# A change to a kernel

A Trainium2 kernel in raw Bass for eight cores. Each change is traced through the code before it is run; then its result is given, and at the end why.

## The inputs

From the reference program:

~~~python
D_MODEL = 1024
BATCH = 4
SEQ = 8192
DEPTH = 1
ATTN_HEADS = 8
HEAD_DIM = 64
ATTN_QK_WIDTH = ATTN_HEADS * 2 * HEAD_DIM
ATTN_V_WIDTH = ATTN_HEADS * 2 * HEAD_DIM
ATTN_WIDTH = ATTN_V_WIDTH
CONV_WIDTH = D_MODEL
CONV_K = 3
N_BRANCHES = 2
NUM_BUCKETS = 32
MAX_DISTANCE = 128
Q_BLOCK = 128
DEEPNORM_ALPHA = (2.0 * DEPTH) ** 0.25
DEEPNORM_BETA = (8.0 * DEPTH) ** -0.25
LN_EPS = 1e-5
RMS_EPS = 1e-5
NEG_INF = -1e30
IN_WIDTHS = [ATTN_QK_WIDTH, ATTN_QK_WIDTH, ATTN_V_WIDTH, ATTN_WIDTH,
             CONV_WIDTH, CONV_WIDTH, CONV_WIDTH, CONV_WIDTH]
IN_SPLITS = [int(s) for s in np.cumsum(IN_WIDTHS)[:-1]]
IN_TOTAL = int(sum(IN_WIDTHS))
kernel_name = "hybrid_diffattn_shortconv_gated_merge"
def setup_inputs(seed: int = 0) -> dict:
    key = jax.random.key(seed)
    ks = jax.random.split(key, 24)
    f32 = jnp.float32
    d = D_MODEL
    x = jax.random.normal(ks[0], (BATCH, SEQ, d), f32)
    c = jax.random.normal(ks[1], (BATCH, d), f32)
    w_ada = jax.random.normal(ks[2], (DEPTH, d, 3 * d), f32) * (d ** -0.5) * 0.1
    b_ada = jax.random.normal(ks[3], (DEPTH, 3 * d), f32) * 0.02
    col_scale = [1.0, 1.0, DEEPNORM_BETA, 1.0, 1.0, 1.0, DEEPNORM_BETA, 1.0]
    pieces = [jax.random.normal(kk, (DEPTH, d, wdt), f32) * (d ** -0.5) * sc
              for kk, wdt, sc in zip(jax.random.split(ks[4], len(IN_WIDTHS)), IN_WIDTHS, col_scale)]
    w_in = jnp.concatenate(pieces, axis=-1)
    lambda_q1 = jax.random.normal(ks[5], (DEPTH, HEAD_DIM), f32) * 0.1
    lambda_k1 = jax.random.normal(ks[6], (DEPTH, HEAD_DIM), f32) * 0.1
    lambda_q2 = jax.random.normal(ks[7], (DEPTH, HEAD_DIM), f32) * 0.1
    lambda_k2 = jax.random.normal(ks[8], (DEPTH, HEAD_DIM), f32) * 0.1
    subln_gain = 1.0 + 0.02 * jax.random.normal(ks[9], (DEPTH, 2 * HEAD_DIM), f32)
    rel_bias = jax.random.normal(ks[10], (NUM_BUCKETS, ATTN_HEADS), f32) * 0.3
    conv_w = jax.random.normal(ks[11], (DEPTH, CONV_K, CONV_WIDTH), f32) * (CONV_K ** -0.5)
    w_branch = jax.random.normal(ks[12], (DEPTH, N_BRANCHES, ATTN_WIDTH, d), f32) * (ATTN_WIDTH ** -0.5) * DEEPNORM_BETA
    w_gate = jax.random.normal(ks[13], (DEPTH, d, N_BRANCHES * d), f32) * (d ** -0.5)
    b_gate = jax.random.normal(ks[14], (DEPTH, N_BRANCHES * d), f32) * 0.1
    w_out = jax.random.normal(ks[15], (DEPTH, d, d), f32) * (d ** -0.5) * DEEPNORM_BETA
    ln_gain = 1.0 + 0.02 * jax.random.normal(ks[16], (DEPTH, d), f32)
    ln_bias = 0.02 * jax.random.normal(ks[17], (DEPTH, d), f32)
    return {"x": x, "c": c, "w_ada": w_ada, "b_ada": b_ada, "w_in": w_in,
            "lambda_q1": lambda_q1, "lambda_k1": lambda_k1, "lambda_q2": lambda_q2, "lambda_k2": lambda_k2,
            "subln_gain": subln_gain, "rel_bias": rel_bias, "conv_w": conv_w, "w_branch": w_branch,
            "w_gate": w_gate, "b_gate": b_gate, "w_out": w_out, "ln_gain": ln_gain, "ln_bias": ln_bias}
~~~

## The kernel

This version passes the check below. Parts that the changes do not touch are left out, as marked.

~~~python
import math
from contextlib import ExitStack
import numpy as np
import concourse.bass as bass
import concourse.mybir as mybir
from concourse.bass_utils import run_bass_kernel_spmd
F32 = mybir.dt.float32
BF16 = mybir.dt.bfloat16
ALU = mybir.AluOpType
AF = mybir.ActivationFunctionType
AX = mybir.AxisListType
D = 1024
S = 8192
NCORES = 8
LN_EPS = 1e-5
RMS_EPS = 1e-5
LAMBDA_INIT = 0.8 - 0.6 * math.exp(0.0)
ALPHA = 2.0 ** 0.25
NF = 512
class _Op:
    __slots__ = ("eng", "fn", "dma", "deps", "need", "sem", "val", "prev", "idx", "phase")
class Sched:
    NP = 12
    def __init__(self, nc, es):
# ... lines 25 to 36 left out
        self.phase = 0
    def add(self, eng, fn, reads=(), writes=(), dma=False):
        op = _Op()
        op.eng, op.fn, op.dma = eng, fn, dma
        op.need, op.sem, op.val, op.prev = False, None, None, 0
        op.idx = self.n
        op.phase = self.phase
        self.n += 1
        cand = []
        wset = set(writes)
        for k in reads:
            if k in wset:
                continue
            w = self.lastw.get(k)
            if w is not None:
                cand.append(w)
        for k in wset:
            w = self.lastw.get(k)
            if w is not None:
                cand.append(w)
            cand.extend(self.readers.get(k, ()))
        latest = {}
        deps = []
        seen = set()
        for d in cand:
            if id(d) in seen:
                continue
            seen.add(id(d))
            if d.dma:
                deps.append(d)
                continue
            if d.eng == "pe" and eng == "pe" and not dma:
                continue
            if d.phase != self.phase:
                continue
            cur = latest.get(d.eng)
            if cur is None or d.idx > cur.idx:
                latest[d.eng] = d
        for d in latest.values():
            d.need = True
            deps.append(d)
        op.deps = deps
        for k in wset:
            self.lastw[k] = op
            self.readers[k] = []
        for k in reads:
            if k not in wset:
                self.readers.setdefault(k, []).append(op)
        self.ops.append(op)
        return op
    def dma(self, eng, out, in_, reads=(), writes=()):
        return self.add(eng, lambda e: e.dma_start(out=out, in_=in_), reads, writes, dma=True)
    def _pool(self, q):
        if q not in self.dpool:
            self.dpool[q] = [self.es.enter_context(self.nc.semaphore(f"d_{q}_{i}")) for i in range(self.NP)]
            self.dval[q] = [0] * self.NP
            self.dcnt[q] = 0
        return self.dpool[q]
    def run(self, name):
        nc = self.nc
        ops, self.ops = self.ops, []
        for op in ops:
# ... lines 99 to 107 left out
            elif op.need:
                if op.eng not in self.sem:
                    self.sem[op.eng] = self.es.enter_context(nc.semaphore(f"s_{op.eng}"))
# ... lines 111 to 118 left out
        def mk(e):
            def body(eng):
                waited = sched.waited.setdefault(e, {})
                for op in by.get(e, ()):
                    w = {}
# ... lines 124 to 133 left out
                    for k, (sem, val) in w.items():
                        if waited.get(k, 0) < val:
                            eng.wait_ge(sem, val)
                            waited[k] = val
# ... lines 138 to 142 left out
                if e in sched.dpool:
                    for slot, sem in enumerate(sched.dpool[e]):
                        v = sched.dval[e][slot]
                        k = id(sem)
                        if v > 0 and waited.get(k, 0) < v:
                            eng.wait_ge(sem, v)
                            waited[k] = v
# ... lines 150 to 156 left out
        self.phase += 1
def MM(out, lhsT, rhs, start=True, stop=True):
    return lambda e: e.matmul(out, lhsT, rhs, start=start, stop=stop)
def TR(out, in_, idn):
    return lambda e: e.transpose(out, in_, idn)
def ACTV(out, in_, func, bias=None, scale=None):
    kw = {}
    if bias is not None:
        kw["bias"] = bias
    if scale is not None:
        kw["scale"] = scale
    return lambda e: e.activation(out, in_, func, **kw)
def TT(out, in0, in1, op):
    return lambda e: e.tensor_tensor(out, in0, in1, op)
def TS(out, in0, s1, s2, op0, op1=None):
    if op1 is None:
        return lambda e: e.tensor_scalar(out, in0, s1, None, op0)
    return lambda e: e.tensor_scalar(out, in0, s1, s2, op0, op1)
def STT(out, in0, scalar, in1, op0, op1):
    return lambda e: e.scalar_tensor_tensor(out, in0, scalar, in1, op0, op1)
def CP(out, in_):
    return lambda e: e.tensor_copy(out, in_)
def MSET(out, v):
    return lambda e: e.memset(out, v)
def build_nc():
    nc = bass.Bass("TRN2", target_bir_lowering=False)
    def din(name, shape, dt=F32):
        return nc.dram_tensor(name, list(shape), dt, kind="ExternalInput").ap()
# ... lines 185 to 207 left out
    out = nc.dram_tensor("out", [4096, D], F32, kind="ExternalOutput").ap()
    skind = "Internal"
    kT_scr = nc.dram_tensor("kT_scr", [8, 128, S], BF16, kind=skind).ap()
    v_scr = nc.dram_tensor("v_scr", [8, 128, 64, 128], BF16, kind=skind).ap()
    qT_scr = nc.dram_tensor("qT_scr", [8, 128, 4096], BF16, kind=skind).ap()
    uT_scr = nc.dram_tensor("uT_scr", [8, 128, 8, 512], BF16, kind=skind).ap()
    o_scr = nc.dram_tensor("o_scr", [8, 128, 8, 512], BF16, kind=skind).ap()
    ya_scr = nc.dram_tensor("ya_scr", [8, 128, 8, 512], BF16, kind=skind).ap()
    yc_scr = nc.dram_tensor("yc_scr", [8, 128, 8, 512], BF16, kind=skind).ap()
    fp_scr_t = nc.dram_tensor("fp_scr", [8, NF], F32, kind=skind)
    fp_scr = fp_scr_t.ap()
    with ExitStack() as es:
        sc = Sched(nc, es)
        def sb(name, shape, dt=F32):
            return es.enter_context(nc.sbuf_tensor(name, list(shape), dt))
        PS = [es.enter_context(nc.psum_tensor(f"ps{i}", [128, 1024], F32)) for i in range(4)]
        PSB = [p.bitcast(BF16) for p in PS]
        def bk(i, h=None):
            if h is None:
                return [("ps", i, 0), ("ps", i, 1)]
            return [("ps", i, h)]
        def pv(b, n=512):
            return PS[b[0]][:, b[1] * 512: b[1] * 512 + n]
        psrot = [0]
        def next_bank():
            i = psrot[0] % 8
            psrot[0] += 1
            return (i // 2, i % 2)
        ident_f = sb("ident_f", [128, 128])
        ident = sb("ident", [128, 128], BF16)
        ones_bf = sb("ones_bf", [128, 128], BF16)
        ones_f = sb("ones_f", [128, 128])
# ... lines 240 to 245 left out
        neglam = sb("neglam", [128, 1])
        gain08 = sb("gain08", [128, 1])
        uTh = sb("uTh", [128, 8, 128], BF16)
        hmask = sb("hmask", [128, 128])
        TPb = sb("TPb", [128, 8, 2, 64], BF16)
        convw = sb("convw", [128, 8, 3])
        bgate = sb("bgate", [128, 16])
        with ExitStack() as p0:
            def sb0(name, shape, dt=F32):
                return p0.enter_context(nc.sbuf_tensor(name, list(shape), dt))
# ... lines 256 to 314 left out
            sc.add("dve", TT(G1[:], PS[1][:], bag[:], ALU.add), reads=["bag"], writes=bk(1) + ["G1"])
            sc.add("dve", TS(G1[:], G1[:], 1.0, None, ALU.add), writes=["G1"])
            sc.add("pe", MM(PS[2][0:8, 0:NF], rba[:, :], aug[:, :]), reads=["rba0", "rba1", "aug"], writes=bk(2, 0))
            sc.add("act", ACTV(fps[:], PS[2][0:8, 0:NF], AF.Exp, bias=nrb[:, 0:1]), reads=["nrb"],
                   writes=bk(2, 0) + ["fps"])
            sc.dma("sp", fp_scr, fps[:], reads=["fps"], writes=["fp_scr"])
            for hf in range(2):
                for dl in range(2):
                    sc.dma("sp", TPf[64 * hf:64 * hf + 64, :, dl, :],
                           bass.AP(fp_scr_t, hf * 256 + 128 * (1 - dl), [[1, 64], [NF, 8], [1, 64]]),
                           reads=["fp_scr"], writes=[("TPf", hf, dl)])
            sc.add("dve", CP(TPb[:], TPf[:]), reads=[("TPf", hf, dl) for hf in range(2) for dl in range(2)],
                   writes=["TPb"])
            sc.run("p0")
        def load_weight_bf16(dst, dst_key, src_cols, ncols, stg, stg_key, slot_ctr, colblk=256):
            for c0 in range(0, ncols, colblk):
                s = slot_ctr[0] % 2
                slot_ctr[0] += 1
                src = src_cols(c0, c0 + colblk).rearrange("(k p) c -> p k c", p=128)
                sc.dma("sp", stg[s][:, :, 0:colblk], src, writes=[(stg_key, s)])
                if s == 0:
                    sc.add("act", ACTV(dst[:, :, c0:c0 + colblk], stg[s][:, :, 0:colblk], AF.Copy),
                           reads=[(stg_key, s)], writes=[(dst_key, c0 // colblk)])
                else:
                    sc.add("dve", CP(dst[:, :, c0:c0 + colblk], stg[s][:, :, 0:colblk]),
                           reads=[(stg_key, s)], writes=[(dst_key, c0 // colblk)])
        def wkeys(dst_key, c0, c1, colblk=256):
            return [(dst_key, i) for i in range(c0 // colblk, (c1 - 1) // colblk + 1)]
        ev = [0]
        def evac(out_ap, in_ap, reads, writes, scale=None, bias=None):
            ev[0] += 1
            if ev[0] % 2 == 0:
# ... lines 347 to 359 left out
        with ExitStack() as pa:
            def sba(name, shape, dt=F32):
                return pa.enter_context(nc.sbuf_tensor(name, list(shape), dt))
# ... lines 363 to 381 left out
            def ld_x(src_rows, s):
                sc.dma("sp", xt[s][:], src_rows.rearrange("(a p) d -> p a d", p=128), writes=[("xt", s)])
# ... lines 384 to 398 left out
            def ln_uT(s):
                for dmc in range(8):
                    b = next_bank()
                    for a in range(4):
                        sc.add("pe", TR(PSB[b[0]][:, b[1] * 1024 + a * 128: b[1] * 1024 + (a + 1) * 128],
                                        xn[s][:, a, dmc * 128:(dmc + 1) * 128], ident[:]),
                               reads=[("xn", s, a), "ident"], writes=bk(*b))
                    evac(uT[s][:, dmc, :], PSB[b[0]][:, b[1] * 1024: b[1] * 1024 + 512],
                         reads=["scale1", "modc"], writes=bk(*b) + [("uT", s, dmc)],
                         scale=scale1[:, dmc:dmc + 1], bias=modc[:, dmc:dmc + 1])
            def proj_fm(w, wkey, src, src_key, dst, dst_key, scale=None):
                for m in range(8):
                    pump_wa(1)
                    b = next_bank()
                    for k in range(8):
                        sc.add("pe", MM(pv(b), w[:, k, m * 128:(m + 1) * 128], src[:, k, :],
                                        start=(k == 0), stop=(k == 7)),
                               reads=[src_key + (k,)] + wkeys(wkey, m * 128, (m + 1) * 128), writes=bk(*b))
                    evac(dst[:, m, :], pv(b), reads=[], writes=bk(*b) + [dst_key + (m,)], scale=scale)
# ... lines 418 to 489 left out
            for dmc in range(8):
# ... lines 491 to 494 left out
                evac(uTh[:, dmc, :], PSB[b[0]][:, b[1] * 1024: b[1] * 1024 + 128], reads=["scale1", "modc"],
                     writes=bk(*b) + [("uTh", dmc)], scale=scale1[:, dmc:dmc + 1], bias=modc[:, dmc:dmc + 1])
            sc.run("pA")
        with ExitStack() as pb:
            def sbb(name, shape, dt=F32):
                return pb.enter_context(nc.sbuf_tensor(name, list(shape), dt))
            KT = [sbb(f"KT{i}", [128, S], BF16) for i in range(2)]
            VT = [sbb(f"VT{i}", [128, 64, 128], BF16) for i in range(2)]
            QT = [sbb(f"QT{i}", [128, 4096], BF16) for i in range(2)]
            NPB = 5
            PB = [sbb(f"PB{i}", [128, 1024], BF16) for i in range(NPB)]
            OE = [sbb(f"OE{i}", [128, 1024]) for i in range(2)]
            LE = [sbb(f"LE{i}", [128, 1024]) for i in range(2)]
            OS = [sbb(f"OS{i}", [128, 512]) for i in range(2)]
            SQ = [sbb(f"SQ{i}", [128, 512]) for i in range(2)]
            MS = sbb("MS", [128, 512])
            LL = [sbb(f"LL{i}", [128, 512]) for i in range(2)]
            ON = [sbb(f"ON{i}", [128, 512], BF16) for i in range(2)]
            lneps = sbb("lneps", [128, 1])
            sc.add("dve", MSET(lneps[:], -0.5 * math.log(RMS_EPS)), writes=["lneps"])
            pbc = [0]
            onc = [0]
            qst = [0, 0]
            lpend = []
            NQS = 3
            QS = [sbb(f"QS{i}", [128, 1024], BF16) for i in range(NQS)]
            def load_head(h):
                hs = h % 2
                sc.dma("sp", KT[hs][:], kT_scr[h], reads=[("kT_scr", t) for t in range(16)], writes=[("KT", hs)])
                sc.dma("sp", VT[hs][:], v_scr[h], reads=[("v_scr", t, a) for t in range(16) for a in range(4)],
                       writes=[("VT", hs)])
                sc.dma("sp", QT[hs][:], qT_scr[h], reads=[("qT_scr", j) for j in range(8)], writes=[("QT", hs)])
            items = []
            fifo = []
            cc = 0
            for h in range(8):
                for j in range(8):
                    e = cc % 2
                    cc += 1
                    for kb in range(8 * j + 8):
                        items.append(("u", h, j, kb, e))
                        while fifo and fifo[0][0] <= len(items):
                            items.append(fifo.pop(0)[1])
                    for n_, nm in ((2, "le"), (4, "g1"), (6, "g2"), (8, "g3"), (10, "p1"), (12, "p2"), (14, "p3"),
                                   (16, "p4"), (18, "p5"), (22, "f3"), (24, "f4"), (26, "f5"), (28, "f6")):
                        fifo.append((len(items) + n_, (nm, h, j, e)))
                    fifo.sort(key=lambda t_: t_[0])
            for f_ in fifo:
                items.append(f_[1])
                items.append(("nop",))
                items.append(("nop",))
            slot_of = {}
            kcnt = 0
            for i_, it_ in enumerate(items):
                if it_[0] in ("u", "f3"):
                    slot_of[i_] = kcnt % 2
                    kcnt += 1
            def col0(j, kb):
                return max(0, kb - 8 * j) * 64
            def m2(t):
                return t[:].rearrange("p (m n) -> p m n", m=2)
            def stage1(idx):
                it = items[idx]
                s = slot_of.get(idx, 0)
                if it[0] == "u":
                    _, h, j, kb, e = it
                    hs = h % 2
                    c0 = col0(j, kb)
                    qs = slice(j * 512 + c0, (j + 1) * 512)
                    ks = slice(kb * 128, (kb + 1) * 128)
                    sc.add("pe", MM(PS[s][:, c0:512], KT[hs][0:64, ks], QT[hs][0:64, qs]),
                           reads=[("KT", hs), ("QT", hs)], writes=bk(s, 0))
                    sc.add("pe", MM(PS[s][:, 512 + c0:1024], KT[hs][64:128, ks], QT[hs][64:128, qs]),
                           reads=[("KT", hs), ("QT", hs)], writes=bk(s, 1))
                elif it[0] == "f3":
                    e = it[3]
                    sc.add("pe", MM(PS[s][:, 0:512], ones_f[:], SQ[e][:]), reads=[("SQ", e), "ones_f"], writes=bk(s, 0))
            ust = {}
            def stage2a(idx):
                it = items[idx]
                s = slot_of.get(idx, 0)
                if it[0] == "f3":
                    e = it[3]
                    sc.add("dve", TS(MS[:], PS[s][:, 0:512], 1.0 / 128.0, RMS_EPS, ALU.mult, ALU.add),
                           reads=[], writes=bk(s, 0) + ["MS"])
                    return
                if it[0] != "u":
                    return
                _, h, j, kb, e = it
                hs = h % 2
                if j == 4 and kb == 0 and h + 1 < 8:
                    load_head(h + 1)
                p = pbc[0] % NPB
                pbc[0] += 1
                ust[idx] = p
                pk = [("PB", p)]
                c0 = col0(j, kb)
                P3 = m2(PB[p])
                sc.add("act", ACTV(P3[:, :, c0:512], m2(PS[s])[:, :, c0:512], AF.Exp), reads=[], writes=bk(s) + pk)
                d0 = 0 if kb >= 8 * j else 1
                nd = 2 - d0 if kb < 8 * j + 7 else 1
                if kb >= 8 * j - 1:
                    band = P3[:, :, c0:c0 + 64 * nd].rearrange("p m (d x) -> p m d x", x=64)
                    tab = bass.AP(TPb, h * 128 + d0 * 64 + 63, [[1024, 128], [0, 2], [64, nd], [-1, 64]])
                    sc.add("dve", TT(band, band, tab, ALU.mult), reads=["TPb"], writes=pk)
            def stage2b(idx):
                it = items[idx]
                s = slot_of.get(idx, 0)
                if it[0] == "g1":
                    e = it[3]
                    sc.add("dve", TT(LL[e][:], LE[e][:, 0:512], LE[e][:, 512:1024], ALU.mult),
                           reads=[("LE", e)], writes=[("LL", e)])
                    return
                if it[0] in ("g2", "g3"):
                    e = it[3]
                    cs_ = slice(0, 256) if it[0] == "g2" else slice(256, 512)
                    sc.add("dve", (lambda o_: lambda en: en.reciprocal(o_, o_))(LL[e][:, cs_]), reads=[], writes=[("LL", e)])
                    return
                if it[0] == "p1":
                    e = it[3]
                    sc.add("dve", TT(OE[e][:, 0:512], OE[e][:, 0:512], LE[e][:, 512:1024], ALU.mult),
                           reads=[("LE", e)], writes=[("OE", e)])
                    return
                if it[0] == "p2":
                    e = it[3]
                    sc.add("dve", TT(OE[e][:, 512:1024], OE[e][:, 512:1024], LE[e][:, 0:512], ALU.mult),
                           reads=[("LE", e)], writes=[("OE", e)])
                    return
                if it[0] == "p3":
                    e = it[3]
                    sc.add("dve", TT(OS[e][:], OE[e][:, 0:512], OE[e][:, 512:1024], ALU.add),
                           reads=[("OE", e)], writes=[("OS", e)])
                    return
                if it[0] == "p4":
                    e = it[3]
                    sc.add("dve", TT(OS[e][:], OS[e][:], LL[e][:], ALU.mult), reads=[("LL", e)], writes=[("OS", e)])
                    return
                if it[0] == "p5":
                    e = it[3]
                    sc.add("dve", TT(SQ[e][:], OS[e][:], OS[e][:], ALU.mult), reads=[("OS", e)], writes=[("SQ", e)])
                    return
                if it[0] == "nop":
                    return
                if it[0] == "le":
                    e = it[3]
                    sc.add("act", ACTV(LE[e][:], PS[3][:], AF.Copy), reads=[], writes=bk(3) + [("LE", e)])
                    return
                if it[0] == "f3":
                    return
                if it[0] == "f4":
                    sc.add("act", ACTV(MS[:], MS[:], AF.Ln), reads=[], writes=["MS"])
                    return
                if it[0] == "f5":
                    sc.add("act", ACTV(MS[:], MS[:], AF.Exp, scale=-0.5), reads=[], writes=["MS"])
                    return
                if it[0] == "f6":
                    _, h, j, e = it
                    o = onc[0] % 2
                    onc[0] += 1
                    sc.add("dve", STT(ON[o][:], OS[e][:], gain08[:, 0:1], MS[:], ALU.mult, ALU.mult),
                           reads=[("OS", e), "MS", "gain08"], writes=[("ON", o)])
                    sc.dma("sp", o_scr[j][:, h, :], ON[o][:], reads=[("ON", o)], writes=[("o_scr", j, h)])
                    return
                _, h, j, kb, e = it
                hs = h % 2
                nkb = 8 * j + 8
                p = ust.pop(idx)
                pk = [("PB", p)]
                st, sp_ = (kb == 0), (kb == nkb - 1)
                c0 = col0(j, kb)
                for m in range(2):
                    sc.add("pe", MM(PS[2][:, m * 512 + c0:(m + 1) * 512], VT[hs][:, kb, :],
                                    PB[p][:, m * 512 + c0:(m + 1) * 512], start=st, stop=sp_),
                           reads=pk + [("VT", hs)], writes=bk(2, m))
                gpos, gfirst = kb % 4, (kb < 4)
                g0 = col0(j, kb - gpos)
                if gpos == 0:
                    qst[0] = p
                    qst[1] += 1
                q = qst[1] % NQS
                def emit_L(q_, g0_, st_, sp__):
                    for m in range(2):
                        sc.add("pe", MM(PS[3][:, m * 512 + g0_:(m + 1) * 512], ones_bf[:],
                                        QS[q_][:, m * 512 + g0_:(m + 1) * 512], start=st_, stop=sp__),
                               reads=[("QS", q_), "ones_bf"], writes=bk(3, m))
                if gpos == 1 and lpend:
                    emit_L(*lpend.pop())
                Q3, P3 = m2(QS[q]), m2(PB[p])
                if gpos == 1:
                    F3 = m2(PB[qst[0]])
                    if c0 > g0:
                        sc.add("dve", CP(Q3[:, :, g0:c0], F3[:, :, g0:c0]), reads=[("PB", qst[0])],
                               writes=[("QS", q)])
                    sc.add("dve", TT(Q3[:, :, c0:512], F3[:, :, c0:512], P3[:, :, c0:512], ALU.add),
                           reads=[("PB", qst[0])] + pk, writes=[("QS", q)])
                elif gpos > 1:
                    sc.add("dve", TT(Q3[:, :, c0:512], Q3[:, :, c0:512], P3[:, :, c0:512], ALU.add),
                           reads=pk, writes=[("QS", q)])
                if gpos == 3:
                    if sp_:
                        emit_L(q, g0, gfirst, True)
                    else:
                        lpend.append((q, g0, gfirst, False))
                if kb == nkb - 1:
                    sc.add("dve", CP(OE[e][:, 0:512], PS[2][:, 0:512]), reads=[], writes=bk(2, 0) + [("OE", e)])
                    sc.add("dve", TS(OE[e][:, 512:1024], PS[2][:, 512:1024], neglam[:, 0:1], None, ALU.mult),
                           reads=["neglam"], writes=bk(2, 1) + [("OE", e)])
            load_head(0)
            stage1(0)
            stage1(1)
            for idx in range(len(items)):
                stage2a(idx)
                if idx + 2 < len(items):
                    stage1(idx + 2)
                stage2b(idx)
            sc.run("pB")
        with ExitStack() as pc:
            def sbc(name, shape, dt=F32):
                return pc.enter_context(nc.sbuf_tensor(name, list(shape), dt))
            wc = sbc("wc", [128, 8, 5120], BF16)
            stg = [sbc(f"stgC{i}", [128, 8, 256]) for i in range(2)]
            uT = [sbc(f"uTc{i}", [128, 8, 512], BF16) for i in range(2)]
            oT = [sbc(f"oTc{i}", [128, 8, 512], BF16) for i in range(2)]
            ya = [sbc(f"yac{i}", [128, 8, 512], BF16) for i in range(2)]
            yc = [sbc(f"ycc{i}", [128, 8, 512], BF16) for i in range(2)]
# ... lines 720 to 724 left out
            t2 = [sbc(f"t2{i}", [128, 512]) for i in range(2)]
            def mm8(b, wcol0, rhs_list, rkeys, n=512):
                for k in range(8):
                    sc.add("pe", MM(pv(b, n), wc[:, k, wcol0:wcol0 + 128], rhs_list[k], start=(k == 0), stop=(k == 7)),
                           reads=rkeys + wkeys("wc", wcol0, wcol0 + 128), writes=bk(*b))
            hk = [("uTh", d) for d in range(8)]
            hl = [uTh[:, k, :] for k in range(8)]
            def halo(cb):
                b1 = next_bank()
                mm8(b1, 2048 + cb * 128, hl, hk, n=128)
                b2 = next_bank()
                mm8(b2, 3072 + cb * 128, hl, hk, n=128)
                sc.add("dve", TT(vh[:, cb, :], pv(b1, 128), hmask[:], ALU.mult), reads=["hmask"],
                       writes=bk(*b1) + [("vh", cb)])
                sc.add("dve", TT(vh[:, cb, :], pv(b2, 128), vh[:, cb, :], ALU.mult), reads=[],
                       writes=bk(*b2) + [("vh", cb)])
            def ld_c1b(j):
                s = j % 2
                sc.dma("sp", uT[s][:], uT_scr[j], reads=[("uT_scr", j)], writes=[("uTc", s)])
            def ld_c1(j):
                s = j % 2
                sc.dma("sp", uT[s][:], uT_scr[j], reads=[("uT_scr", j)], writes=[("uTc", s)])
                sc.dma("sp", oT[s][:], o_scr[j], reads=[("o_scr", j, h) for h in range(8)], writes=[("oTc", s)])
# ... lines 748 to 750 left out
            def load_wc(c0):
                s_ = ctr[0] % 2
                ctr[0] += 1
                src = w_in[:, 3072 + c0:3072 + c0 + 256].rearrange("(k p) c -> p k c", p=128)
                sc.dma("sp", stg[s_][:], src, writes=[("stgC", s_)])
                if s_ == 0:
                    sc.add("act", ACTV(wc[:, :, c0:c0 + 256], stg[s_][:], AF.Copy), reads=[("stgC", s_)],
# ... lines 758 to 762 left out
            def pump_wc(n):
                for _ in range(n):
                    if wq_c1:
                        load_wc(wq_c1.pop(0))
# ... lines 767 to 828 left out
        with ExitStack() as pd:
            def sbd(name, shape, dt=F32):
                return pd.enter_context(nc.sbuf_tensor(name, list(shape), dt))
# ... lines 832 to 849 left out
            rs2 = [sbd(f"rs2{i}", [128, 1]) for i in range(2)]
            def mmw(b, w, wkey, wcol0, rhs_list, rkeys):
                for k in range(8):
                    sc.add("pe", MM(pv(b), w[:, k, wcol0:wcol0 + 128], rhs_list[k], start=(k == 0), stop=(k == 7)),
                           reads=rkeys + wkeys(wkey, wcol0, wcol0 + 128), writes=bk(*b))
            def ld_c2(j):
                s = j % 2
                sc.dma("sp", uT[s][:], uT_scr[j], reads=[("uT_scr", j)], writes=[("uTd", s)])
                sc.dma("sp", ya[s][:], ya_scr[j], reads=[("ya_scr", j)], writes=[("yad", s)])
                sc.dma("sp", yc[s][:], yc_scr[j], reads=[("yc_scr", j)], writes=[("ycd", s)])
# ... lines 860 to 862 left out
            ctr = [0]
            def load_w2(dst, key, src, c0):
                s_ = ctr[0] % 2
                ctr[0] += 1
                sc.dma("sp", stg[s_][:], src[:, c0:c0 + 256].rearrange("(k p) c -> p k c", p=128), writes=[("stgD", s_)])
                if s_ == 0:
                    sc.add("act", ACTV(dst[:, :, c0:c0 + 256], stg[s_][:], AF.Copy), reads=[("stgD", s_)],
                           writes=[(key, c0 // 256)])
                else:
                    sc.add("dve", CP(dst[:, :, c0:c0 + 256], stg[s_][:]), reads=[("stgD", s_)], writes=[(key, c0 // 256)])
# ... lines 873 to 878 left out
            def pump_w2(n):
                for _ in range(n):
                    if wq_c2:
                        load_w2(*wq_c2.pop(0))
# ... lines 883 to 943 left out
def _bucket(n):
    if n < 16:
        return n
    v = np.log(np.float32(n) / np.float32(16.0)) / np.float32(math.log(128 / 16)) * np.float32(16.0)
    return min(16 + int(np.float32(v)), 31)
# ... lines 949 to 1010 left out
def out_rows(core):
    return np.arange(S).reshape(64, 2, 64)[:, core % 2].reshape(-1)
_NC_CACHE = {}
# ... lines 1014 to 1026 left out
~~~

## The check

Each version is built for the chip and then run in the instruction-level simulator with its race detector on. The run must end, and the outputs must be finite and agree with the reference within bounds. A version can fail by a data race, a semaphore race, a deadlock, NaN or inf, wrong values, a read of memory that it has not written, or a refusal by the build. The simulator fills memory that was never written with NaN and refuses most reads of bytes that still belong to an earlier tile. The race detector takes semaphore waits and drains, with what follows from them, as order. Queue order serves between TensorE's matmuls and transposes, except in the row-tile case below; on another engine it does not order a compute instruction's write after an earlier compute instruction's read, whatever the distance. It also counts as data races, when nothing orders them, two engines on one PSUM bank and 32-partition quadrant, reads included; two matmuls from different row tiles of one tiling mode into one bank and quadrant; and two Pool instructions in which different Q7 cores both read or both write the same 16 partitions, the cores being counted from each operand's start partition. A wait on an engine's compute instruction covers its earlier compute instructions. Most reads of SBUF or PSUM bytes last written under another tensor's name are refused, padding included.

## Change 1, to the kernel above

~~~diff
--- before.py
+++ after.py
@@ -323,7 +323,7 @@
                     sc.dma("sp", TPf[64 * hf:64 * hf + 64, :, dl, :],
                            bass.AP(fp_scr_t, hf * 256 + 128 * (1 - dl), [[1, 64], [NF, 8], [1, 64]]),
                            reads=["fp_scr"], writes=[("TPf", hf, dl)])
-            sc.add("dve", CP(TPb[:], TPf[:]), reads=[("TPf", hf, dl) for hf in range(2) for dl in range(2)],
+            sc.add("dve", CP(TPb[:], TPf[:, :, :, ::-1]), reads=[("TPf", hf, dl) for hf in range(2) for dl in range(2)],
                    writes=["TPb"])
             sc.run("p0")
         def load_weight_bf16(dst, dst_key, src_cols, ncols, stg, stg_key, slot_ctr, colblk=256):
@@ -501,212 +501,199 @@
             KT = [sbb(f"KT{i}", [128, S], BF16) for i in range(2)]
             VT = [sbb(f"VT{i}", [128, 64, 128], BF16) for i in range(2)]
             QT = [sbb(f"QT{i}", [128, 4096], BF16) for i in range(2)]
-            NPB = 5
-            PB = [sbb(f"PB{i}", [128, 1024], BF16) for i in range(NPB)]
-            OE = [sbb(f"OE{i}", [128, 1024]) for i in range(2)]
-            LE = [sbb(f"LE{i}", [128, 1024]) for i in range(2)]
-            OS = [sbb(f"OS{i}", [128, 512]) for i in range(2)]
-            SQ = [sbb(f"SQ{i}", [128, 512]) for i in range(2)]
-            MS = sbb("MS", [128, 512])
-            LL = [sbb(f"LL{i}", [128, 512]) for i in range(2)]
-            ON = [sbb(f"ON{i}", [128, 512], BF16) for i in range(2)]
-            lneps = sbb("lneps", [128, 1])
-            sc.add("dve", MSET(lneps[:], -0.5 * math.log(RMS_EPS)), writes=["lneps"])
-            pbc = [0]
-            onc = [0]
-            qst = [0, 0]
-            lpend = []
-            NQS = 3
-            QS = [sbb(f"QS{i}", [128, 1024], BF16) for i in range(NQS)]
+            NPB = 7
+            PB = [sbb(f"PB{i}", [128, 2, 2, 256], BF16) for i in range(NPB)]
+            OE = [sbb(f"OE{i}", [128, 512]) for i in range(2)]
+            LE = [sbb(f"LE{i}", [128, 512]) for i in range(2)]
+            OS = [sbb(f"OS{i}", [128, 256]) for i in range(2)]
+            SQ = [sbb(f"SQ{i}", [128, 256]) for i in range(2)]
+            MS = sbb("MS", [128, 256])
+            LL = [sbb(f"LL{i}", [128, 256]) for i in range(2)]
+            ON = [sbb(f"ON{i}", [128, 256], BF16) for i in range(2)]
+            NQS = 4
+            QS = [sbb(f"QS{i}", [128, 2, 2, 256], BF16) for i in range(2)]
+            QF = [sbb(f"QF{i}", [128, 2, 256], BF16) for i in range(NQS)]
             def load_head(h):
                 hs = h % 2
                 sc.dma("sp", KT[hs][:], kT_scr[h], reads=[("kT_scr", t) for t in range(16)], writes=[("KT", hs)])
                 sc.dma("sp", VT[hs][:], v_scr[h], reads=[("v_scr", t, a) for t in range(16) for a in range(4)],
                        writes=[("VT", hs)])
                 sc.dma("sp", QT[hs][:], qT_scr[h], reads=[("qT_scr", j) for j in range(8)], writes=[("QT", hs)])
-            items = []
-            fifo = []
-            cc = 0
+            units = []
+            post = {}
+            pend = []
+            strip = 0
             for h in range(8):
-                for j in range(8):
-                    e = cc % 2
-                    cc += 1
-                    for kb in range(8 * j + 8):
-                        items.append(("u", h, j, kb, e))
-                        while fifo and fifo[0][0] <= len(items):
-                            items.append(fifo.pop(0)[1])
-                    for n_, nm in ((2, "le"), (4, "g1"), (6, "g2"), (8, "g3"), (10, "p1"), (12, "p2"), (14, "p3"),
-                                   (16, "p4"), (18, "p5"), (22, "f3"), (24, "f4"), (26, "f5"), (28, "f6")):
-                        fifo.append((len(items) + n_, (nm, h, j, e)))
-                    fifo.sort(key=lambda t_: t_[0])
-            for f_ in fifo:
-                items.append(f_[1])
-                items.append(("nop",))
-                items.append(("nop",))
-            slot_of = {}
-            kcnt = 0
-            for i_, it_ in enumerate(items):
-                if it_[0] in ("u", "f3"):
-                    slot_of[i_] = kcnt % 2
-                    kcnt += 1
-            def col0(j, kb):
-                return max(0, kb - 8 * j) * 64
-            def m2(t):
-                return t[:].rearrange("p (m n) -> p m n", m=2)
-            def stage1(idx):
-                it = items[idx]
-                s = slot_of.get(idx, 0)
-                if it[0] == "u":
-                    _, h, j, kb, e = it
-                    hs = h % 2
-                    c0 = col0(j, kb)
-                    qs = slice(j * 512 + c0, (j + 1) * 512)
-                    ks = slice(kb * 128, (kb + 1) * 128)
-                    sc.add("pe", MM(PS[s][:, c0:512], KT[hs][0:64, ks], QT[hs][0:64, qs]),
-                           reads=[("KT", hs), ("QT", hs)], writes=bk(s, 0))
-                    sc.add("pe", MM(PS[s][:, 512 + c0:1024], KT[hs][64:128, ks], QT[hs][64:128, qs]),
-                           reads=[("KT", hs), ("QT", hs)], writes=bk(s, 1))
-                elif it[0] == "f3":
-                    e = it[3]
-                    sc.add("pe", MM(PS[s][:, 0:512], ones_f[:], SQ[e][:]), reads=[("SQ", e), "ones_f"], writes=bk(s, 0))
-            ust = {}
-            def stage2a(idx):
-                it = items[idx]
-                s = slot_of.get(idx, 0)
-                if it[0] == "f3":
-                    e = it[3]
-                    sc.add("dve", TS(MS[:], PS[s][:, 0:512], 1.0 / 128.0, RMS_EPS, ALU.mult, ALU.add),
+                for jj in range(16):
+                    for u in range(2 * jj + 2):
+                        units.append(("u", h, jj, u, strip % 2))
+                        for f_ in [f_ for f_ in pend if f_[0] <= len(units)]:
+                            pend.remove(f_)
+                            if f_[1] == "f3":
+                                units.append(("f3", f_[2], f_[3], 0, f_[4]))
+                            else:
+                                post.setdefault(len(units) - 1, []).append(f_[1:])
+                    last = len(units)
+                    for n_, nm in ((1, "le"), (2, "g1"), (3, "g2"), (3, "p1"), (4, "p2"), (5, "p3"),
+                                   (6, "p4"), (7, "p5"), (9, "f3"), (11, "f4"), (12, "f5"), (13, "f6")):
+                        pend.append((last + n_, nm, h, jj, strip % 2))
+                    strip += 1
+            tail = pend
+            def kcol(jj, kb):
+                return max(0, kb - 4 * jj) * 64
+            def stage1(n):
+                kind, h, jj, u, e = units[n]
+                s = n % 2
+                if kind == "f3":
+                    sc.add("pe", MM(PS[s][:, 0:256], ones_f[:], SQ[e][:]), reads=[("SQ", e), "ones_f"],
+                           writes=bk(s, 0))
+                    return
+                hs = h % 2
+                c0 = 128 if u == 2 * jj + 1 else 0
+                qs = slice(jj * 256 + c0, (jj + 1) * 256)
+                for a in range(2):
+                    kb = 2 * u + a
+                    for m in range(2):
+                        rows = slice(64 * m, 64 * m + 64)
+                        sc.add("pe", MM(PS[s][:, m * 512 + a * 256 + c0:m * 512 + a * 256 + 256],
+                                        KT[hs][rows, kb * 128:(kb + 1) * 128], QT[hs][rows, qs]),
+                               reads=[("KT", hs), ("QT", hs)], writes=bk(s, m))
+            def stage2(n):
+                kind, h, jj, u, e = units[n]
+                s = n % 2
+                if kind == "f3":
+                    sc.add("dve", TS(MS[:], PS[s][:, 0:256], 1.0 / 128.0, RMS_EPS, ALU.mult, ALU.add),
                            reads=[], writes=bk(s, 0) + ["MS"])
                     return
-                if it[0] != "u":
-                    return
-                _, h, j, kb, e = it
-                hs = h % 2
-                if j == 4 and kb == 0 and h + 1 < 8:
+                if jj == 8 and u == 0 and h + 1 < 8:
                     load_head(h + 1)
-                p = pbc[0] % NPB
-                pbc[0] += 1
-                ust[idx] = p
+                p = n % NPB
                 pk = [("PB", p)]
-                c0 = col0(j, kb)
-                P3 = m2(PB[p])
-                sc.add("act", ACTV(P3[:, :, c0:512], m2(PS[s])[:, :, c0:512], AF.Exp), reads=[], writes=bk(s) + pk)
-                d0 = 0 if kb >= 8 * j else 1
-                nd = 2 - d0 if kb < 8 * j + 7 else 1
-                if kb >= 8 * j - 1:
-                    band = P3[:, :, c0:c0 + 64 * nd].rearrange("p m (d x) -> p m d x", x=64)
-                    tab = bass.AP(TPb, h * 128 + d0 * 64 + 63, [[1024, 128], [0, 2], [64, nd], [-1, 64]])
-                    sc.add("dve", TT(band, band, tab, ALU.mult), reads=["TPb"], writes=pk)
-            def stage2b(idx):
-                it = items[idx]
-                s = slot_of.get(idx, 0)
-                if it[0] == "g1":
-                    e = it[3]
-                    sc.add("dve", TT(LL[e][:], LE[e][:, 0:512], LE[e][:, 512:1024], ALU.mult),
+                c0 = 128 if u == 2 * jj + 1 else 0
+                src = PS[s][:].rearrange("p (m a x) -> p m a x", m=2, a=2)
+                dst = PB[p][:].rearrange("p a m x -> p m a x")
+                sc.add("act", ACTV(dst[:, :, :, c0:256], src[:, :, :, c0:256], AF.Exp), reads=[], writes=bk(s) + pk)
+                def band(out, d0, nd, na):
+                    tab = bass.AP(TPb, h * 128 + d0 * 64, [[1024, 128], [0, 2 * na], [1, 64 * nd]] if na == 1 else
+                                  [[1024, 128], [0, 2], [0, 2], [1, 64 * nd]])
+                    sc.add("dve", TT(out, out, tab, ALU.mult), reads=["TPb"], writes=pk)
+                if u == 2 * jj - 1:
+                    band(PB[p][:, 1, :, 0:64], 1, 1, 1)
+                elif u == 2 * jj:
+                    band(bass.AP(PB[p], 0, [[1024, 128], [576, 2], [256, 2], [1, 128]]), 0, 2, 2)
+                elif u == 2 * jj + 1:
+                    band(PB[p][:, 0, :, 128:256], 0, 2, 1)
+                    band(PB[p][:, 1, :, 192:256], 0, 1, 1)
+            def halves(bank, lhs, rhs, c0, st, sp, rkeys):
+                for t in range(2):
+                    rows = slice(64 * t, 64 * t + 64)
+                    o3 = PS[bank][:, t * 512:(t + 1) * 512].rearrange("p (m x) -> p m x", m=2)
+                    sc.add("pe", MM(o3[:, :, c0:256], lhs[rows, :], rhs[rows, :, c0:256], start=st, stop=sp),
+                           reads=rkeys, writes=bk(bank, t))
+            def pvmm(n):
+                kind, h, jj, u, e = units[n]
+                hs, p = h % 2, n % NPB
+                for a in range(2):
+                    kb = 2 * u + a
+                    halves(2, VT[hs][:, kb, :], PB[p][:, a, :, :], kcol(jj, kb), kb == 0, kb == 4 * jj + 3,
+                           [("PB", p), ("VT", hs)])
+            def l_sum(item):
+                q_, st_, sp_ = item
+                halves(3, ones_bf[:], QF[q_][:], 0, st_, sp_, [("QF", q_), "ones_bf"])
+            quads = [0]
+            def sums(n):
+                kind, h, jj, u, e = units[n]
+                if u % 2 == 0:
+                    return None
+                quads[0] += 1
+                q, w = quads[0] % NQS, quads[0] % 2
+                pa = (n - 1 if units[n - 1][0] == "u" else n - 2) % NPB
+                pb_ = n % NPB
+                A, B, F = PB[pa], PB[pb_], QF[q]
+                kk = [("QF", q)]
+                if u < 2 * jj:
+                    sc.add("dve", TT(QS[w][:], A[:], B[:], ALU.add), reads=[("PB", pa), ("PB", pb_)], writes=[("QS", w)])
+                    sc.add("dve", TT(F[:], QS[w][:, 0], QS[w][:, 1], ALU.add), reads=[("QS", w)], writes=kk)
+                else:
+                    sc.add("pool", CP(F[:, :, 0:64], A[:, 0, :, 0:64]), reads=[("PB", pa)], writes=kk)
+                    sc.add("dve", TT(F[:, :, 64:256], A[:, 0, :, 64:256], A[:, 1, :, 64:256], ALU.add),
+                           reads=[("PB", pa)], writes=kk)
+                    sc.add("dve", TT(F[:, :, 128:256], F[:, :, 128:256], B[:, 0, :, 128:256], ALU.add),
+                           reads=[("PB", pb_)], writes=kk)
+                    sc.add("dve", TT(F[:, :, 192:256], F[:, :, 192:256], B[:, 1, :, 192:256], ALU.add),
+                           reads=[("PB", pb_)], writes=kk)
+                return (q, u == 1, u == 2 * jj + 1)
+            def finish(nm, h, jj, e):
+                if nm == "le":
+                    sc.add("act", ACTV(LE[e][:], PS[3][:, 0:512], AF.Copy), reads=[], writes=bk(3, 0) + [("LE", e)])
+                    sc.add("dve", TT(LE[e][:], PS[3][:, 512:1024], LE[e][:], ALU.add), reads=[],
+                           writes=bk(3, 1) + [("LE", e)])
+                elif nm == "g1":
+                    sc.add("pool", TT(LL[e][:], LE[e][:, 0:256], LE[e][:, 256:512], ALU.mult),
                            reads=[("LE", e)], writes=[("LL", e)])
-                    return
-                if it[0] in ("g2", "g3"):
-                    e = it[3]
-                    cs_ = slice(0, 256) if it[0] == "g2" else slice(256, 512)
-                    sc.add("dve", (lambda o_: lambda en: en.reciprocal(o_, o_))(LL[e][:, cs_]), reads=[], writes=[("LL", e)])
-                    return
-                if it[0] == "p1":
-                    e = it[3]
-                    sc.add("dve", TT(OE[e][:, 0:512], OE[e][:, 0:512], LE[e][:, 512:1024], ALU.mult),
+                elif nm == "g2":
+                    sc.add("dve", (lambda o_: lambda en: en.reciprocal(o_, o_))(LL[e][:]), reads=[], writes=[("LL", e)])
+                elif nm == "p1":
+                    sc.add("pool", TT(OE[e][:, 0:256], OE[e][:, 0:256], LE[e][:, 256:512], ALU.mult),
                            reads=[("LE", e)], writes=[("OE", e)])
-                    return
-                if it[0] == "p2":
-                    e = it[3]
-                    sc.add("dve", TT(OE[e][:, 512:1024], OE[e][:, 512:1024], LE[e][:, 0:512], ALU.mult),
+                elif nm == "p2":
+                    sc.add("pool", TT(OE[e][:, 256:512], OE[e][:, 256:512], LE[e][:, 0:256], ALU.mult),
                            reads=[("LE", e)], writes=[("OE", e)])
-                    return
-                if it[0] == "p3":
-                    e = it[3]
-                    sc.add("dve", TT(OS[e][:], OE[e][:, 0:512], OE[e][:, 512:1024], ALU.add),
-                           reads=[("OE", e)], writes=[("OS", e)])
-                    return
-                if it[0] == "p4":
-                    e = it[3]
-                    sc.add("dve", TT(OS[e][:], OS[e][:], LL[e][:], ALU.mult), reads=[("LL", e)], writes=[("OS", e)])
-                    return
-                if it[0] == "p5":
-                    e = it[3]
-                    sc.add("dve", TT(SQ[e][:], OS[e][:], OS[e][:], ALU.mult), reads=[("OS", e)], writes=[("SQ", e)])
-                    return
-                if it[0] == "nop":
-                    return
-                if it[0] == "le":
-                    e = it[3]
-                    sc.add("act", ACTV(LE[e][:], PS[3][:], AF.Copy), reads=[], writes=bk(3) + [("LE", e)])
-                    return
-                if it[0] == "f3":
-                    return
-                if it[0] == "f4":
+                elif nm == "p3":
+                    sc.add("dve", STT(OS[e][:], OE[e][:, 256:512], neglam[:, 0:1], OE[e][:, 0:256], ALU.mult, ALU.add),
+                           reads=[("OE", e), "neglam"], writes=[("OS", e)])
+                elif nm == "p4":
+                    sc.add("pool", TT(OS[e][:], OS[e][:], LL[e][:], ALU.mult), reads=[("LL", e)], writes=[("OS", e)])
+                elif nm == "p5":
+                    sc.add("pool", TT(SQ[e][:], OS[e][:], OS[e][:], ALU.mult), reads=[("OS", e)], writes=[("SQ", e)])
+                elif nm == "f4":
                     sc.add("act", ACTV(MS[:], MS[:], AF.Ln), reads=[], writes=["MS"])
-                    return
-                if it[0] == "f5":
+                elif nm == "f5":
                     sc.add("act", ACTV(MS[:], MS[:], AF.Exp, scale=-0.5), reads=[], writes=["MS"])
-                    return
-                if it[0] == "f6":
-                    _, h, j, e = it
-                    o = onc[0] % 2
-                    onc[0] += 1
+                elif nm == "f6":
+                    o = jj % 2
                     sc.add("dve", STT(ON[o][:], OS[e][:], gain08[:, 0:1], MS[:], ALU.mult, ALU.mult),
                            reads=[("OS", e), "MS", "gain08"], writes=[("ON", o)])
-                    sc.dma("sp", o_scr[j][:, h, :], ON[o][:], reads=[("ON", o)], writes=[("o_scr", j, h)])
-                    return
-                _, h, j, kb, e = it
-                hs = h % 2
-                nkb = 8 * j + 8
-                p = ust.pop(idx)
-                pk = [("PB", p)]
-                st, sp_ = (kb == 0), (kb == nkb - 1)
-                c0 = col0(j, kb)
-                for m in range(2):
-                    sc.add("pe", MM(PS[2][:, m * 512 + c0:(m + 1) * 512], VT[hs][:, kb, :],
-                                    PB[p][:, m * 512 + c0:(m + 1) * 512], start=st, stop=sp_),
-                           reads=pk + [("VT", hs)], writes=bk(2, m))
-                gpos, gfirst = kb % 4, (kb < 4)
-                g0 = col0(j, kb - gpos)
-                if gpos == 0:
-                    qst[0] = p
-                    qst[1] += 1
-                q = qst[1] % NQS
-                def emit_L(q_, g0_, st_, sp__):
-                    for m in range(2):
-                        sc.add("pe", MM(PS[3][:, m * 512 + g0_:(m + 1) * 512], ones_bf[:],
-                                        QS[q_][:, m * 512 + g0_:(m + 1) * 512], start=st_, stop=sp__),
-                               reads=[("QS", q_), "ones_bf"], writes=bk(3, m))
-                if gpos == 1 and lpend:
-                    emit_L(*lpend.pop())
-                Q3, P3 = m2(QS[q]), m2(PB[p])
-                if gpos == 1:
-                    F3 = m2(PB[qst[0]])
-                    if c0 > g0:
-                        sc.add("dve", CP(Q3[:, :, g0:c0], F3[:, :, g0:c0]), reads=[("PB", qst[0])],
-                               writes=[("QS", q)])
-                    sc.add("dve", TT(Q3[:, :, c0:512], F3[:, :, c0:512], P3[:, :, c0:512], ALU.add),
-                           reads=[("PB", qst[0])] + pk, writes=[("QS", q)])
-                elif gpos > 1:
-                    sc.add("dve", TT(Q3[:, :, c0:512], Q3[:, :, c0:512], P3[:, :, c0:512], ALU.add),
-                           reads=pk, writes=[("QS", q)])
-                if gpos == 3:
-                    if sp_:
-                        emit_L(q, g0, gfirst, True)
-                    else:
-                        lpend.append((q, g0, gfirst, False))
-                if kb == nkb - 1:
-                    sc.add("dve", CP(OE[e][:, 0:512], PS[2][:, 0:512]), reads=[], writes=bk(2, 0) + [("OE", e)])
-                    sc.add("dve", TS(OE[e][:, 512:1024], PS[2][:, 512:1024], neglam[:, 0:1], None, ALU.mult),
-                           reads=["neglam"], writes=bk(2, 1) + [("OE", e)])
+                    sc.dma("sp", o_scr[jj // 2][:, h, o * 256:(o + 1) * 256], ON[o][:], reads=[("ON", o)],
+                           writes=[("o_scr", jj // 2, h, o)])
+            def drain_pv(e):
+                sc.add("dve", CP(OE[e][:], PS[2][:, 0:512]), reads=[], writes=bk(2, 0) + [("OE", e)])
+                sc.add("dve", TT(OE[e][:], PS[2][:, 512:1024], OE[e][:], ALU.add), reads=[],
+                       writes=bk(2, 1) + [("OE", e)])
             load_head(0)
             stage1(0)
             stage1(1)
-            for idx in range(len(items)):
-                stage2a(idx)
-                if idx + 2 < len(items):
-                    stage1(idx + 2)
-                stage2b(idx)
+            NU = len(units)
+            ready = []
+            for n in range(NU + 1):
+                if n < NU:
+                    stage2(n)
+                prev = units[n - 1] if n > 0 else None
+                isu = prev is not None and prev[0] == "u"
+                if ready:
+                    l_sum(ready.pop(0))
+                if isu:
+                    pvmm(n - 1)
+                if n + 2 < NU:
+                    stage1(n + 2)
+                if isu:
+                    got = sums(n - 1)
+                    if got:
+                        ready.append(got)
+                    if prev[3] == 2 * prev[2] + 1:
+                        drain_pv(prev[4])
+                for f_ in post.get(n - 1, []):
+                    finish(*f_)
+            for it in ready:
+                l_sum(it)
+            for f_ in tail:
+                if f_[1] == "f3":
+                    e = f_[4]
+                    sc.add("pe", MM(PS[0][:, 0:256], ones_f[:], SQ[e][:]), reads=[("SQ", e), "ones_f"], writes=bk(0, 0))
+                    sc.add("dve", TS(MS[:], PS[0][:, 0:256], 1.0 / 128.0, RMS_EPS, ALU.mult, ALU.add),
+                           reads=[], writes=bk(0, 0) + ["MS"])
+                else:
+                    finish(*f_[1:])
             sc.run("pB")
         with ExitStack() as pc:
             def sbc(name, shape, dt=F32):
@@ -744,7 +731,7 @@
             def ld_c1(j):
                 s = j % 2
                 sc.dma("sp", uT[s][:], uT_scr[j], reads=[("uT_scr", j)], writes=[("uTc", s)])
-                sc.dma("sp", oT[s][:], o_scr[j], reads=[("o_scr", j, h) for h in range(8)], writes=[("oTc", s)])
+                sc.dma("sp", oT[s][:], o_scr[j], reads=[("o_scr", j, h, o) for h in range(8) for o in range(2)], writes=[("oTc", s)])
             tc_ = [0]
             ld_c1(0)
             ctr = [0]
~~~

### Trace

1. The diff, hunk by hunk.
   - p0: `CP(TPb[:], TPf[:, :, :, ::-1])` reverses the last axis (64) of the table; touches TPb, TPf.
   - pB buffers: PB becomes 7 tiles [128,2,2,256] in (a, m, x) order; OE, LE, OS, SQ, MS, LL, ON shrink to 256-column strips; QS 2 tiles, QF 4 tiles [128,2,256]; lneps goes.
   - pB schedule: 16 strips of 256 queries per head, units of two key blocks; `post`, `pend`, `tail` replace `items`.
   - `stage1`: four score matmuls into PS[s], rows 0-63 and 64-127 by m. `stage2`: Exp and band multiply. `halves`: contraction split in rows 0-63 and 64-127, banks t=0 and t=1 of PS[2] or PS[3].
   - `sums`, `finish`, `drain_pv`: work on dve, pool and act; o_scr keys gain `o`.
   - pC: `ld_c1` reads the new keys.

2. Table. Before: element d0*64+63-x was read with step -1, so value TPf[63-x]. Now TPb holds TPf[63-x] at x, and is read with step 1 from d0*64. For nd=2 the old pattern was [64,2],[-1,64]; the new [1,128] gives d*64+x. The same values. Row of TPb is 8*2*64=1024, matching the partition step. A negative-step source view on a DVE copy is a read; the old kernel used step -1 too. Closed.

3. Score layout. Strip jj covers 256 queries of the core, from 4 blocks of 64, so key blocks of 128: strip 256 local queries = 4 local blocks = 512 global positions = 4 key blocks. Units u in 0..2jj+1, kb 0..4jj+3. Full blocks kb<4jj; u=2jj holds kb=4jj (kcol 0) and 4jj+1 (kcol 64); u=2jj+1 holds 4jj+2 (128), 4jj+3 (192). `c0` is 0 or 128. Score a=1 in u=2jj is computed from 0, with columns 0..63 above the diagonal: unused if kcol 64 is honoured. `pvmm` uses kcol; `sums` is checked in step 8.

4. Score matmuls: m=0 uses rows 0-63 and bank (s,0); m=1 uses rows 64-127 and bank (s,1). Two row tiles, each in its own bank. Two matmuls in bank (s,m), a=0 and a=1, both start=True, both same row tile and disjoint columns. The second start clears the bits of the bank, not data; nothing accumulates there. Closed. f3 in slot s: ones_f with full 128 rows in bank (s,0). Could it collide with a different row tile matmul in the same bank? Prior use of slot s was consumed: unit n+2's matmul depends on the reader of unit n, since `bk(s)` is a write in stage2(n). The earlier matmuls are therefore complete through the act wait. For f3 at n: only bk(s,0) is read by dve; stage1(n+2) writes (s,0) after the dve TS, and (s,1) after the older act reader. Closed.

5. `halves`: t=0 rows 0-63 to bank (bank,0), t=1 rows 64-127 to (bank,1); output all 128 partitions. Different row tiles, different banks. Each bank only ever has one row tile. The output AP o3[:, :, c0:256] is 3D [2, 256-c0], at most 512 columns; rhs[rows, :, c0:256] matches. ones_bf[:] indexed `lhs[rows,:]` on an AP and VT[hs][:,kb,:] likewise, both fine. Start at kb==0, kcol 0 for jj>0; for jj=0, kb=0 gives kcol 0 also. So the start write covers all 512 columns of the bank, and later narrower ones add. Stop at kb 4jj+3. Sum of the two banks by `drain_pv` gives the full contraction. Here OE columns 0-255 are m=0 and 256-511 m=1. Closed.

6. Is the PS[2] reuse ordered? Strip end: pvmm(last), then `drain_pv` in the same iteration (n-1 last), which writes bk(2,0) and bk(2,1). Next strip's pvmm comes after in trace, so it depends on dve. PS[3]: `l_sum` of the last quad is queued at iteration n=last+1, `ready.append`, popped in iteration last+2. "le" is scheduled for pend last_len+1. Let L = len(units) after the strip, so last index L-1. `pend` entry L+1 is served when len(units) reaches L+1, i.e. after unit index L is appended, put in post[L]; run at iteration n=L+1, at its end. The last quad got ready at iteration n=L (prev = L-1), popped at n=L+1 before `finish`. So l_sum precedes le. The next strip's first l_sum: its u=1 is index L+1 at the earliest, sums at n=L+2, l_sum at n=L+3, after le. Closed.

7. An f3 interleaving matter: the list `[f_ for f_ in pend if f_[0] <= len(units)]` is fixed per u, but len may grow when f3 is appended; then later f_ in the same snapshot go to post[len-1]. Order within the strip: le L+1, g1 +2, g2 and p1 +3, p2 +4, p3 +5, p4 +6, p5 +7, f3 +9, f4 +11, f5 +12, f6 +13. f3 unit placed at index k=L+9 or so (appended when len≥L+9). SQ written by p5 in post[L+6], run at n=L+7. stage1(k) with k=L+9 runs at iteration n=L+7, where `stage1(n+2)` comes before `finish` in that iteration. Does p5 then precede the f3 matmul in trace?

8. Count it exactly. p5 at L+7 is served once len = L+7, post[L+6]; run when n-1=L+6, n=L+7, at the iteration's end. f3 is served once len = L+9, and takes index L+9. stage1(L+9) is called at n=L+7, before post. So the f3 matmul is traced before p5 of its own strip writes SQ[e], unless another f3 unit shifts indices. With no other f3 between, the matmul reads SQ[e] from two strips earlier.
   Correction check on the count: after unit index L appended, len is L+1; le goes to post[len-1]=post[L]. For p5: len L+7, post[L+6]; `finish` loops `post.get(n - 1)`, n=L+7. For f3: len L+9 gives units.append at index L+9. stage1(n+2)=stage1(L+9) needs n=L+7. In the loop body `stage1(n + 2)` stands above `for f_ in post.get(n - 1, [])`. The order is confirmed.

9. First trip. h=0, jj=0: units 0,1; L=2. Then jj=1: units from index 2, four of them, L'=6. jj=2 follows. Strip 0: le served at len 3, post[2]; g1 post[3]; g2, p1 post[4]; p2 post[5]; p3 post[6]; p4 post[7]; p5 at len 9, post[8]; f3 at len 11, index 11. stage1(11) at n=9: matmul reads SQ[0]. p5 runs at n=9 after it. Since SQ[0] has no earlier writer, this is a read of SQ[0] never written under that name. `lastw` has no entry for ("SQ",0), so no wait. Does any f3 of an earlier strip delay? None exists before strip 0. Is p5 possibly moved earlier? Its entry 7+2=9, served on `f_[0] <= len(units)`, no earlier.

10. What the read meets. SQ0 is allocated in pB over SBUF freed by pA, so its bytes were last written under another tensor's name or never. The check refuses either. The matmul is on the pe queue, without a wait on the pool write; the pool write p5 in fact gets a dependency on the pe read (WAR). So this read is certain on every schedule to precede the write.

11. Remaining places, briefly. `sums` diagonal: F columns 0-63 copied from A a=0, then 64-256 A0+A1, then B0 from 128, B1 from 192: correct. Its pool copy and dve writes share key QF, ordered by waits. Previous-unit index skips at most one f3: two f3s between are not evident. Band AP at u=2jj: a step 576 = 512+64, so a=1 starts at column 64, m step 256, 128 columns; right. u=2jj-1, a=1, 64 columns with table 1; right. Pool operands are all SBUF, and pool instructions work on the same 16 partitions per core. p1 uses LE columns 256-511 and OE 0-255, right.

12. Weighing. The earliest fault is the f3 matmul at unit 11 reading SQ[0] one step before p5's first write; it is met in every run. Would a race be reported first? The pool write waits on the pe read through `readers`, so no unordered pair arises; the read itself is refused as foreign or unwritten bytes. Had it been allowed, later strips would carry stale squares and give wrong values. The forecast is a refused read.

Verdict before the run: it reads memory that it has not written, or goes out of bounds (chance of passing: 4 in 100).

### Result

The version read memory that it had not written, or went out of bounds.

~~~text
RuntimeError: Attempt to read data for sbuf tensor SQ0 (id: 84) accessed memory that's potentially conflicting with
  - xn1 (line 362, 
~~~

## Trying a fix

Steps 8 to 10 found it: `SQ0` (id 84) is read by the first `f3` before `p5`; `xn1` names the older bytes, and the message is cut there. The same early timing at head boundaries overwrites `MS` and `OS` before `f6`, so later slots and four rotating tiles are needed.

~~~diff
--- before.py
+++ after.py
@@ -504,10 +504,10 @@
             NPB = 7
             PB = [sbb(f"PB{i}", [128, 2, 2, 256], BF16) for i in range(NPB)]
-            OE = [sbb(f"OE{i}", [128, 512]) for i in range(2)]
-            LE = [sbb(f"LE{i}", [128, 512]) for i in range(2)]
-            OS = [sbb(f"OS{i}", [128, 256]) for i in range(2)]
-            SQ = [sbb(f"SQ{i}", [128, 256]) for i in range(2)]
-            MS = sbb("MS", [128, 256])
-            LL = [sbb(f"LL{i}", [128, 256]) for i in range(2)]
+            OE = [sbb(f"OE{i}", [128, 512]) for i in range(4)]
+            LE = [sbb(f"LE{i}", [128, 512]) for i in range(4)]
+            OS = [sbb(f"OS{i}", [128, 256]) for i in range(4)]
+            SQ = [sbb(f"SQ{i}", [128, 256]) for i in range(4)]
+            MS = [sbb(f"MS{i}", [128, 256]) for i in range(4)]
+            LL = [sbb(f"LL{i}", [128, 256]) for i in range(4)]
             ON = [sbb(f"ON{i}", [128, 256], BF16) for i in range(2)]
             NQS = 4
@@ -527,5 +527,5 @@
                 for jj in range(16):
                     for u in range(2 * jj + 2):
-                        units.append(("u", h, jj, u, strip % 2))
+                        units.append(("u", h, jj, u, strip % 4))
                         for f_ in [f_ for f_ in pend if f_[0] <= len(units)]:
                             pend.remove(f_)
@@ -536,6 +536,6 @@
                     last = len(units)
                     for n_, nm in ((1, "le"), (2, "g1"), (3, "g2"), (3, "p1"), (4, "p2"), (5, "p3"),
-                                   (6, "p4"), (7, "p5"), (9, "f3"), (11, "f4"), (12, "f5"), (13, "f6")):
-                        pend.append((last + n_, nm, h, jj, strip % 2))
+                                   (6, "p4"), (7, "p5"), (12, "f3"), (14, "f4"), (15, "f5"), (16, "f6")):
+                        pend.append((last + n_, nm, h, jj, strip % 4))
                     strip += 1
             tail = pend
@@ -563,6 +563,6 @@
                 s = n % 2
                 if kind == "f3":
-                    sc.add("dve", TS(MS[:], PS[s][:, 0:256], 1.0 / 128.0, RMS_EPS, ALU.mult, ALU.add),
-                           reads=[], writes=bk(s, 0) + ["MS"])
+                    sc.add("dve", TS(MS[e][:], PS[s][:, 0:256], 1.0 / 128.0, RMS_EPS, ALU.mult, ALU.add),
+                           reads=[], writes=bk(s, 0) + [("MS", e)])
                     return
                 if jj == 8 and u == 0 and h + 1 < 8:
@@ -648,11 +648,11 @@
                     sc.add("pool", TT(SQ[e][:], OS[e][:], OS[e][:], ALU.mult), reads=[("OS", e)], writes=[("SQ", e)])
                 elif nm == "f4":
-                    sc.add("act", ACTV(MS[:], MS[:], AF.Ln), reads=[], writes=["MS"])
+                    sc.add("act", ACTV(MS[e][:], MS[e][:], AF.Ln), reads=[], writes=[("MS", e)])
                 elif nm == "f5":
-                    sc.add("act", ACTV(MS[:], MS[:], AF.Exp, scale=-0.5), reads=[], writes=["MS"])
+                    sc.add("act", ACTV(MS[e][:], MS[e][:], AF.Exp, scale=-0.5), reads=[], writes=[("MS", e)])
                 elif nm == "f6":
                     o = jj % 2
-                    sc.add("dve", STT(ON[o][:], OS[e][:], gain08[:, 0:1], MS[:], ALU.mult, ALU.mult),
-                           reads=[("OS", e), "MS", "gain08"], writes=[("ON", o)])
+                    sc.add("dve", STT(ON[o][:], OS[e][:], gain08[:, 0:1], MS[e][:], ALU.mult, ALU.mult),
+                           reads=[("OS", e), ("MS", e), "gain08"], writes=[("ON", o)])
                     sc.dma("sp", o_scr[jj // 2][:, h, o * 256:(o + 1) * 256], ON[o][:], reads=[("ON", o)],
                            writes=[("o_scr", jj // 2, h, o)])
@@ -691,6 +691,6 @@
                     e = f_[4]
                     sc.add("pe", MM(PS[0][:, 0:256], ones_f[:], SQ[e][:]), reads=[("SQ", e), "ones_f"], writes=bk(0, 0))
-                    sc.add("dve", TS(MS[:], PS[0][:, 0:256], 1.0 / 128.0, RMS_EPS, ALU.mult, ALU.add),
-                           reads=[], writes=bk(0, 0) + ["MS"])
+                    sc.add("dve", TS(MS[e][:], PS[0][:, 0:256], 1.0 / 128.0, RMS_EPS, ALU.mult, ALU.add),
+                           reads=[], writes=bk(0, 0) + [("MS", e)])
                 else:
                     finish(*f_[1:])
~~~

`p5` runs by iteration L+9 even when inserted `f3` units shift it, while the `f3` matmul now comes no earlier than L+10. Four tiles per name keep `MS` and `OS` of the last strip of a head intact through `f6` when strips of 2 and 4 units follow. The printed pB tiles total about 135 KiB per partition, below pC's printed total. Left-out uses of Pool and untested arithmetic remain the risk. Chance of passing: 85 in 100.

The patched version passed the check.

The pass confirms the later `f3`; no run tested the extra tiles alone, and the patched version was not run on a chip. The patch cures the fault and keeps the new schedule, giving up SBUF and a shorter gap before `f6`. "four rotating tiles are needed" says too much: `OE`, `LE`, `LL` and `SQ` show no such overwrite in the code. Nor is "same early timing" its cause: `MS` and `OS` are reused too soon.

## Why change 1 failed

The rule, from the check, is that most reads of bytes last written under another tensor's name are refused, this matmul's read of `SQ0` among them. In the kernel before the change, `(18, "p5")` and `(22, "f3")` stood four apart, more than the lookahead of two in `stage1(idx + 2)`. A chip would be harmed: the code makes the matmul read before the squares exist, so the RMS statistic would come from other bytes. Not run.

The trace in hindsight. The forecast was right, by the right cause. Steps 8 and 9 decided it, and the recount agrees.

Step 1 is false in "OE, LE, OS, SQ, MS, LL, ON shrink to 256-column strips": `OE` and `LE` are [128, 512].

Step 3 is false in "`sums` is checked in step 8": step 8 counts the f3 order, and `sums` is checked in step 11.

Step 10 left open whether the bytes were another tensor's or never written; the message settles it as another tensor's.

Step 11 stopped short: `MS` in the failing code is a single tile, and strip 1's f3 (unit 15) rewrites it in `stage2(15)` before strip 0's f6, which runs at the end of n = 15. At a head boundary `OS` is also reused too soon: with `last` = X for strip jj = 15, p3 of the next head's jj = 1 is due at X + 11 and, behind an inserted f3 unit, runs at the end of n = X + 12, before f6 at n = X + 13. Both are recounted from the code; no run showed either. The patched version gives each strip one of four tiles of both names.

No step that decided the case rested on left-out lines.

To carry over. When a software-pipelined loop issues a consumer some units ahead and runs its producer at an iteration's end, compute the consumer's unit index and the producer's iteration for the first strip, and again for strips that inserted units shift: the index minus the iteration must exceed the lookahead.
